# A change to a kernel

A Trainium2 kernel in raw Bass. Each change is traced through the code before it is run; then its result is given, and at the end why.

## The inputs

From the reference program:

~~~python
D_MODEL = 1024
BATCH = 1
SEQ = 512
DEPTH = 2
N_A_LAYERS = DEPTH // 2
N_B_LAYERS = DEPTH - N_A_LAYERS
D_FF = 4 * D_MODEL
NORM_EPS = 1e-6
M_HEADS = 4
M_V_DIM = D_MODEL // M_HEADS
M_QK_DIM = M_V_DIM // 2
M_CHUNK = 64
GATE_SOFTCAP = 15.0
M_QK_COLS = M_HEADS * M_QK_DIM
M_PROJ = 2 * M_QK_COLS + 2 * D_MODEL + 2 * M_HEADS
A_HEADS = 8
A_HEAD_DIM = D_MODEL // (2 * A_HEADS)
A_V_DIM = 2 * A_HEAD_DIM
Q_BLOCK = 128
ROPE_THETA = 10000.0
kernel_name = 'yoco_mlstm_diffattn_hybrid'
_drawn_inputs = setup_inputs
def setup_inputs(seed: int = 0) -> dict:
    key = jax.random.key(seed)
    ks = jax.random.split(key, 16)
    f32 = jnp.float32
    nrm = jax.random.normal
    x = nrm(ks[0], (BATCH, SEQ, D_MODEL), f32)
    positions = jnp.broadcast_to(jnp.arange(SEQ, dtype=jnp.int32)[None, :], (BATCH, SEQ))
    norm_g = 1.0 + 0.02 * nrm(ks[1], (DEPTH, 4, D_MODEL), f32)
    a_w_in = nrm(ks[2], (N_A_LAYERS, D_MODEL, M_PROJ), f32) * D_MODEL ** -0.5
    ig_b = 0.1 * nrm(ks[3], (N_A_LAYERS, M_HEADS), f32)
    fg_b = jnp.linspace(3.0, 6.0, M_HEADS, dtype=f32)[None, :] + 0.1 * nrm(ks[4], (N_A_LAYERS, M_HEADS), f32)
    a_b_gates = jnp.concatenate([ig_b, fg_b], axis=-1)
    a_g_head = 1.0 + 0.02 * nrm(ks[5], (N_A_LAYERS, D_MODEL), f32)
    a_w_out = nrm(ks[6], (N_A_LAYERS, D_MODEL, D_MODEL), f32) * D_MODEL ** -0.5
    kv_norm_g = 1.0 + 0.02 * nrm(ks[7], (D_MODEL,), f32)
    w_kv = nrm(ks[8], (D_MODEL, 2 * D_MODEL), f32) * D_MODEL ** -0.5
    b_w_q = nrm(ks[9], (N_B_LAYERS, D_MODEL, D_MODEL), f32) * D_MODEL ** -0.5
    b_lam = 0.1 * nrm(ks[10], (N_B_LAYERS, 4, A_HEAD_DIM), f32)
    b_g_head = 1.0 + 0.02 * nrm(ks[11], (N_B_LAYERS, D_MODEL), f32)
    b_w_out = nrm(ks[12], (N_B_LAYERS, D_MODEL, D_MODEL), f32) * D_MODEL ** -0.5
    mlp_w_up = nrm(ks[13], (DEPTH, D_MODEL, D_FF), f32) * D_MODEL ** -0.5
    mlp_w_down = nrm(ks[14], (DEPTH, D_FF, D_MODEL), f32) * D_FF ** -0.5
    return {'x': x, 'positions': positions, 'norm_g': norm_g,
            'a_w_in': a_w_in, 'a_b_gates': a_b_gates, 'a_g_head': a_g_head, 'a_w_out': a_w_out,
            'kv_norm_g': kv_norm_g, 'w_kv': w_kv,
            'b_w_q': b_w_q, 'b_lam': b_lam, 'b_g_head': b_g_head, 'b_w_out': b_w_out,
            'mlp_w_up': mlp_w_up, 'mlp_w_down': mlp_w_down}
def setup_inputs(seed=0):
    import zlib
    import numpy as np
    out = dict(_drawn_inputs(seed))
    spreads = {}
    factors = {'a_g_head': 3.498, 'kv_norm_g': 4.651, 'b_g_head': 5.397}
    for name, (base, spread) in spreads.items():
        noise = np.random.default_rng([zlib.crc32(name.encode()), seed]).standard_normal(out[name].shape)
        drawn = base * np.exp(spread * noise) if base else spread * noise
        out[name] = __import__('jax').numpy.asarray(drawn.astype(out[name].dtype))
    for name, factor in factors.items():
        out[name] = (out[name] * factor).astype(out[name].dtype)
    return out
~~~

## The kernel

This version passes the check below. Parts that the changes do not touch are left out, as marked.

~~~python
import math
from contextlib import ExitStack
import numpy as np
import concourse.bass as bass
from concourse import mybir
F32 = mybir.dt.float32
F32R = mybir.dt.float32r
I32 = mybir.dt.int32
ALU = mybir.AluOpType
ACT = mybir.ActivationFunctionType
AX = mybir.AxisListType
P = 128
SEQ, D_MODEL, D_FF = 512, 1024, 4096
T = SEQ // P
C = D_MODEL // P
COLS = 512
UC = 4
EPS = 1e-6
MASKED = -1e30
M_HEADS, M_V, M_QK = 4, 256, 128
CAP = 15.0
VW = M_V + 2
BLK = T * (T + 1) // 2
A_HEADS, A_DIM = 8, 64
# ... lines 25 to 27 left out
U_Q2, U_K2, U_V2, U_OUT2, U_UP2, U_DOWN2, UNITS = 48, 52, 56, 60, 64, 80, 96
G_QK, G_V, G_O, G_OUT, G_UP, G_DOWN = 0, 2, 4, 6, 8, 16
G_Q2, G_K2, G_V2, G_OUT2, G_UP2, G_DOWN2 = 18, 20, 22, 24, 26, 34
UPG = D_FF // COLS
DU = 16
KU = D_FF // (UC * P)
TURN_X0, TURN_YM, TURN_X1, TURN_X2, TURN_YA, TURN_X3 = range(6)
# ... lines 35 to 38 left out
def trunk(nc, x, positions, norm_g, a_w_in, a_b_gates, a_g_head, a_w_out, kv_norm_g, w_kv, b_w_q,
# ... lines 40 to 48 left out
    with ExitStack() as ctx:
# ... lines 50 to 60 left out
        wraw = place("wraw", [P, 2, UC, COLS], F32)
        whi = place("whi", [P, 2, UC, COLS], F32R)
        wlo = place("wlo", [P, 2, UC, COLS], F32R)
        KB = 1024
        ra = at[0]
        at[0] += 32 * KB
        act_hi = place("act_hi", [P, C, SEQ], F32R, ra)
# ... lines 68 to 71 left out
        o_nat = place("o_nat", [P, T, D_MODEL], F32, ra)
        probs = place("probs", [P, 2, 2, SEQ], F32, ra + 16 * KB)
# ... lines 74 to 100 left out
        e_row = place("e_row", [M_HEADS, SEQ], F32, rg + 12 * KB)
        junk_m = place("junk_m", [P, M_V], F32, rg + 10 * KB)
# ... lines 103 to 108 left out
        roped = place("roped", [P, T, COLS], F32, re)
        relu_t = place("relu_t", [P, 2, COLS], F32, re)
# ... lines 111 to 114 left out
        scr_a = place("scr_a", [P, COLS], F32, rs)
        scr_b = place("scr_b", [P, COLS], F32, rs + 2 * KB)
# ... lines 117 to 122 left out
        junk = place("junk", [P, COLS], F32)
# ... lines 124 to 153 left out
        acol = place("acol", [P, 2 * T, M_HEADS], F32)
        den = place("den", [P, T, M_HEADS], F32)
        den2 = place("den2", [P, T, M_HEADS], F32)
        mss = place("mss", [P, T, M_HEADS], F32)
        mfac = place("mfac", [P, T, M_HEADS], F32)
# ... lines 159 to 161 left out
        linv = place("linv", [P, 2, 2, 4], F32, mv_end + 704)
        oss = place("oss", [P, T, A_HEADS], F32)
        orms = place("orms", [P, T, A_HEADS], F32)
        epsc = place("epsc", [P, 1], F32)
        assert at[0] <= nc.sbuf_usable_end, at[0]
        ps = ctx.enter_context(nc.psum_tensor("ps", [P, 8, COLS], F32))
# ... lines 168 to 186 left out
        acol_turned, acol_ready = sem("acol_turned"), sem("acol_ready")
# ... lines 188 to 192 left out
        linv_ready, e2_scaled = sem("linv_ready"), sem("e2_scaled")
        av_done, av_sq, av_evac = sem("av_done"), sem("av_sq"), sem("av_evac")
        mvar_ready, mstd_ready = sem("mvar_ready"), sem("mstd_ready")
# ... lines 196 to 203 left out
        o_done, o_copied, ovar_ready, ostd_ready = sem("o_done"), sem("o_copied"), sem("ovar_ready"), sem("ostd_ready")
        o_squared, o_summed = sem("o_squared"), sem("o_summed")
# ... lines 206 to 221 left out
        def gain_col(u):
            for last, col in ((U_OUT, 0), (U_UP, GC_AHEAD), (U_DOWN, 8 * 2), (U_K2, 8 * 4), (U_OUT2, GC_KV),
# ... lines 224 to 226 left out
        steps = [(J, tuple(range(h, h + n))) for J, n in ((3, 1), (2, 1), (1, 2), (0, 2)) for h in range(0, A_HEADS, n)]
        def last_step(q, b):
            return next(i for i, (J, heads) in enumerate(steps) if J == T - 1 - q and 4 * b + 3 in heads)
        halves = [(q, b) for q in range(T) for b in range(2)]
# ... lines 231 to 235 left out
        def _(sp):
# ... lines 237 to 240 left out
            def short_stage(u0, w, col0, groups):
                for g in range(groups):
                    for s in range(2):
                        load(u0 + 2 * g + s, s, w[:, UC * s:UC * s + UC, col0 + g * COLS:col0 + (g + 1) * COLS])
            def mlp(layer, u_up, u_down):
                w1, w2 = w_up[layer], w_down[layer]
                with sp.Fori(0, UPG) as g:
                    for s in range(2):
                        load(g * 2 + (u_up + s), s, w1[:, UC * s:UC * s + UC, bass.ds(g * COLS, COLS)])
                load_gpost(2 * layer + 1, layer, 3)
                for n in range(2):
                    with sp.Fori(0, KU // 2) as j:
                        for s in range(2):
                            load(j * 2 + (u_down + KU * n + s), s,
                                 w2[:, bass.ds(j * (2 * UC) + UC * s, UC), n * COLS:(n + 1) * COLS])
            def load_gpost(n, layer, i):
                if n:
                    sp.wait_ge(nat_ready, T * (TURN_X1, TURN_X2, TURN_X3)[n - 1] + T)
                sp.dma_start(gpost[:], norm_g[layer, i:i + 1, :].to_broadcast([P, D_MODEL])).then_inc(gpost_in, 16)
# ... lines 260 to 265 left out
            load(0, 0, w_in[:, 0:UC, 0:COLS])
            for t in range(2, T):
                sp.dma_start(x_sb[:, t], x_rows[t]).then_inc(x_in[t], 16)
            load(1, 1, w_in[:, UC:2 * UC, 0:COLS])
# ... lines 270 to 273 left out
            sp.dma_start(inv[:], inv_freq.to_broadcast([P, HALF])).then_inc(pos_in, 16)
            short_stage(U_QK + 2, w_in, COLS, 1)
# ... lines 276 to 278 left out
            sp.dma_start(lam_in[:], b_lam.rearrange("l a d -> l (a d)").to_broadcast([P, 4 * A_DIM])).then_inc(lam_in_s, 16)
# ... lines 280 to 285 left out
            short_stage(U_OUT2, w_out2, 0, 2)
# ... lines 287 to 292 left out
        def _(pool):
# ... lines 294 to 299 left out
            pool.wait_ge(consts_ready, 3)
            g.affine_select(out=sel[:], in_=sel[:], compare_op=ALU.not_equal, fill=1.0, base=0,
                            pattern=[[-1, M_HEADS], [0, P]], channel_multiplier=1).then_inc(consts_ready, 1)
            g.memset(scr_a[:, 0:2 * P], 0.0).then_inc(consts_ready, 1)
            pool.wait_ge(consts_ready, 5)
            g.affine_select(out=scr_a[:, 0:P], in_=scr_a[:, 0:P], compare_op=ALU.is_ge, fill=MASKED, base=0,
                            pattern=[[1, P]], channel_multiplier=-1).then_inc(consts_ready, 1)
            g.affine_select(out=scr_a[:, P:2 * P], in_=scr_a[:, P:2 * P], compare_op=ALU.is_ge, fill=MASKED, base=0,
                            pattern=[[-1, P]], channel_multiplier=1).then_inc(consts_ready, 1)
            def lo_part(u, s):
                pool.wait_ge(whi_ready, u + 1)
                g.tensor_tensor(wlo[:, s], wraw[:, s], whi[:, s].bitcast(F32), ALU.subtract).then_inc(weights_ready, 1)
            with pool.Fori(0, U_OUT2 // 2) as j:
# ... lines 313 to 327 stand in the diff
        @block.scalar
        def _(act):
            a = nc.scalar
            own = [0]
            def done(ins):
                own[0] += 1
                ins.then_inc(act_self, 1)
                act.wait_ge(act_self, own[0])
            def w_hi(u):
                s = u % 2
                if u < UNITS:
                    if is_gained(u):
                        act.wait_ge(gained, n_gained(u))
# ... lines 341 to 344 left out
                    a.activation(whi[:, s], wraw[:, s], ACT.Copy).then_inc(whi_ready, 1)
            def w_hi_at(j, u0, s):
# ... lines 347 to 353 left out
                a.activation(whi[:, s], wraw[:, s], ACT.Copy).then_inc(whi_ready, 1)
            def w_hi_chunk(u, k):
                act.wait_ge(gained, n_gained(u))
                act.wait_ge(unit_used, u - 1)
                ins = a.activation(whi[:, u % 2, k], wraw[:, u % 2, k], ACT.Copy)
                if k == UC - 1:
                    ins.then_inc(whi_ready, 1)
            def tile_hi(turn, t, dst):
                n = order[turn].index(t)
                for j in range(2):
                    act.wait_ge(turned, T * turn + n + 1)
                    a.activation(dst[:, 4 * j:4 * j + 4, P * t:P * t + P],
                                 ps[:, turn_banks[n][j]].rearrange("p (c k) -> p c k", c=4), ACT.Copy).then_inc(acts_hi, 1)
            def x_squares(t, first):
# ... lines 368 to 370 left out
                a.activation(rmsx[:, t:t + 1], ssx[:, t:t + 1], ACT.Sqrt, scale=1.0 / D_MODEL,
                             bias=epsc[:, 0:1]).then_inc(rmsx_ready, 1)
            def first_squares(n, G):
                for t in range(T):
                    wait_bank(act, G, t)
                    a.activation(junk[:], ps[:, t], ACT.Square, accum_out=ssq[:, t, 0:1]).then_inc(sq0, 1)
                    act.wait_ge(sq0, T * n + t + 1)
            def norm_root(n, G, t, mlp):
                wait_bank(act, G + 1, t)
                a.activation(junk[:], ps[:, 4 + t], ACT.Square, accum_out=ssq[:, t, 1:2]).then_inc(sq1, 1)
                act.wait_ge(sq1, T * n + t + 1)
                act.wait_ge(bias0_ready, T * n + t + 1)
                a.activation(rms[:, t:t + 1], ssq[:, t, 1:2], ACT.Sqrt,
                             scale=rx4[:, t:t + 1] if mlp else 1.0 / D_MODEL,
                             bias=bias0[:, t:t + 1]).then_inc(rms_ready, 1)
            def norm_and_turn(n, G, mlp, turn, u_next):
                for t in range(3):
                    norm_root(n, G, t, mlp)
                tile_hi(turn, 0, act_hi)
                tile_hi(turn, 1, act_hi)
                norm_root(n, G, 3, mlp)
                tile_hi(turn, 2, act_hi)
                if turn == TURN_X2:
                    w_hi(u_next + 1)
                tile_hi(turn, 3, act_hi)
                if turn != TURN_X2:
                    w_hi(u_next + 1)
                x_stats(turn)
            def x_stats(turn):
                for t in range(T):
                    act.wait_ge(nat_ready, T * turn + t + 1)
                    x_squares(t, False)
            act.wait_ge(eps_ready, 1)
# ... lines 404 to 411 stand in the diff
            w_hi(1)
            tile_hi(TURN_X0, 2, act_hi)
            tile_hi(TURN_X0, 3, act_hi)
            act.wait_ge(consts_ready, 7)
            a.activation(ident_r[:], ident[:], ACT.Copy).then_inc(consts_r_ready, 1)
            a.activation(sel_r[:], sel[:], ACT.Copy).then_inc(consts_r_ready, 1)
            a.activation(mask_st[:], scr_a[:, 0:P], ACT.Copy).then_inc(consts_r_ready, 1)
            a.activation(mask_ts[:], scr_a[:, P:2 * P], ACT.Copy).then_inc(consts_r_ready, 1)
            act.wait_ge(gw_scaled, 1)
            a.activation(wg_hi[:], wg_raw[:], ACT.Copy).then_inc(gw_hi, 1)
            w_hi(2)
            w_hi(3)
            for h in range(M_HEADS):
                wait_bank(act, G_QK, h)
                a.activation(mq_hi[:, h], ps[:, h], ACT.Copy).then_inc(m_hi, 1)
            act.wait_ge(gates_done, 1)
            act.wait_ge(gw_ready, 2)
            a.activation(g_raw[:], ps[0:8, 4], ACT.Tanh, scale=1.0 / CAP, bias=gate_b15[:, 0:1]).then_inc(tanh_ready, 1)
            act.wait_ge(f_rows_in, 16)
            done(a.activation(e_row[:], f_raw[:], ACT.Exp, scale=-CAP))
            a.activation(sp_row[:], e_row[:], ACT.Ln, bias=1.0).then_inc(sp_ready, 1)
            w_hi(4)
            act.wait_ge(mneg_ready, 1)
            a.activation(e_row[:], b_row[:], ACT.Exp).then_inc(e_ready, 1)
            act.wait_ge(rows_ready, 1)
            a.activation(r_hi[:], r_row[:], ACT.Copy).then_inc(r_hi_ready, 1)
            w_hi(5)
            for h in range(M_HEADS):
                wait_bank(act, G_QK + 1, h)
                a.activation(mk_hi[:, h], ps[:, 4 + h], ACT.Copy, scale=M_QK ** -0.5).then_inc(m_hi, 1)
# ... lines 442 to 445 left out
            for g in range(2):
                w_hi(U_V + 2 * g + 2)
                w_hi(U_V + 2 * g + 3)
                for t in range(T):
                    wait_bank(act, G_V + g, t)
                    a.activation(mv_hi[:, t, 2 * g:2 * g + 2, 0:M_V],
                                 ps[:, 4 * g + t].rearrange("p (h e) -> p h e", h=2), ACT.Copy).then_inc(m_hi, 1)
            def o_gate(g):
                for t in range(T):
                    wait_bank(act, G_O + g, t)
                    a.activation(y_nat[:, t, g * COLS:(g + 1) * COLS], ps[:, 4 * g + t], ACT.Sigmoid).then_inc(sig_ready, 1)
            def head_decay(h, k):
# ... lines 458 to 461 left out
                b, o = divmod(KSTART[k], COLS)
                a.activation(decay[:, h % 2, KSTART[k]:KSTART[k] + w], ps[:, b, o:o + w], ACT.Exp,
                             bias=acol[:, k, h:h + 1]).then_inc(decay_ready, 1)
            def head_hi(h, k):
                act.wait_ge(p_ready, T * h + k + 1)
                if h >= 2:
                    act.wait_ge(av_done, T * (h - 1))
                sl = slice(KSTART[k], KSTART[k] + P * (T - k))
                a.activation(p_hi[:, h % 2, sl], decay[:, h % 2, sl], ACT.Copy).then_inc(p_hi_ready, 1)
            def head_squares(h, J):
                n = T * h + J
                act.wait_ge(av_done, n + 1)
                if n:
                    act.wait_ge(av_sq, n)
# ... lines 476 to 482 stand in the diff
            w_hi(U_OUT)
            act.wait_ge(acol_ready, 1)
            for h in range(M_HEADS):
                for k in range(T):
                    head_decay(h, k)
                if h == 0:
                    o_gate(1)
                    w_hi(U_OUT + 1)
                for k in range(T):
                    if h:
                        head_squares(h - 1, k)
                    head_hi(h, k)
            done(a.activation(rms[:, 0:1], epsc[:], ACT.Sqrt))
            for k in range(T):
                head_squares(M_HEADS - 1, k)
                if k == 0:
                    heads_root(0, slice(0, M_HEADS - 1))
            heads_root(1, slice(M_HEADS - 1, M_HEADS))
            for t in range(T):
                tile_hi(TURN_YM, t, act_hi)
# ... lines 503 to 507 left out
            def mlp(layer, u_up, u_down, G_up, G_down, n_post):
# ... lines 509 to 518 left out
                def down_part(j, n, s):
# ... lines 520 to 523 left out
                    a.activation(act_hi[:, 4 * s:4 * s + 4], src, ACT.Copy).then_inc(down_hi, 1)
# ... lines 525 to 551 left out
            def rope_hi(G):
                dst = q_hi if G < G_K2 else k_hi
                for t in range(T):
                    act.wait_ge(rope_turned, 4 * (G - G_Q2) + t + 1)
                    a.activation(dst[:, 4 * (G % 2):4 * (G % 2) + 4, P * t:P * t + P],
                                 ps[:, 4 * (G % 2) + t].rearrange("p (h k) -> p h k", h=4), ACT.Copy).then_inc(qk_hi, 1)
# ... lines 558 to 563 left out
            def v_part(g):
                for t in range(T):
                    wait_bank(act, G_V2 + g, t)
                    a.activation(v_hi[:, t, g * COLS:(g + 1) * COLS], ps[:, 4 * g + t], ACT.Copy,
                                 scale=rx[:, t:t + 1]).then_inc(v_hi_s, 1)
# ... lines 569 to 572 left out
            w_hi(U_OUT2)
            def exps(i):
                J, heads = steps[i]
                n = P * (J + 1)
                act.wait_ge(max_ready, i + 1)
                if i >= 2:
                    act.wait_ge(diff_ready, i - 1)
                for m in range(2):
                    for a_ in range(len(heads)):
                        cut = slice(n * a_, n * a_ + n)
                        ins = a.activation(probs[:, i % 2, m, cut], ps[:, 2 * (i % 2) + m, cut], ACT.Exp, scale=A_DIM ** -0.5,
                                           bias=nmax[:, i % 2, m, a_:a_ + 1], accum_out=lsum[:, i % 2, m, a_:a_ + 1])
                ins.then_inc(exp_ready, 1)
            def scale_second(i):
                J, heads = steps[i]
# ... lines 588 to 598 stand in the diff
                act.wait_ge(pt_done, i + 1)
                if i >= 2:
                    act.wait_ge(o_done, i - 1)
                a.activation(pt_hi[:, i % 2, 0:n], ps[:, 4 + i % 2, 0:n], ACT.Copy).then_inc(pt_hi_s, 1)
            def copy_o(q, b):
                act.wait_ge(o_done, last_step(q, b) + 1)
                a.activation(o_nat[:, T - 1 - q, b * COLS:(b + 1) * COLS], ps[:, 6 + b], ACT.Copy).then_inc(o_copied, 1)
            def o_roots(n, t0, t1):
                act.wait_ge(ovar_ready, n + 1)
                a.activation(orms[:, t0:t1], oss[:, t0:t1], ACT.Sqrt, scale=1.0 / (2 * A_DIM),
                             bias=epsc[:, 0:1]).then_inc(ostd_ready, 1)
            exps(0)
            for i in range(len(steps) + 1):
                if i == 1:
                    v_part(1)
                if i >= 1:
                    pt_split(i - 1)
                if 7 <= i < 7 + UC:
                    w_hi_chunk(U_OUT2 + 1, i - 7)
# ... lines 618 to 624 stand in the diff
                if i + 1 == len(steps):
                    done(a.activation(rms[:, 0:1], epsc[:], ACT.Sqrt))
            o_roots(0, 1, T)
            copy_o(T - 1, 1)
            tile_hi(TURN_YA, 1, q_hi)
            tile_hi(TURN_YA, 3, q_hi)
            o_roots(1, 0, 1)
            tile_hi(TURN_YA, 2, q_hi)
            tile_hi(TURN_YA, 0, q_hi)
            w_hi(U_OUT2 + 2)
            w_hi(U_OUT2 + 3)
            first_squares(2, G_OUT2)
# ... lines 637 to 642 left out
        def _(dve):
            v = nc.vector
            own = [0]
            def done(ins):
                own[0] += 1
                ins.then_inc(dve_self, 1)
                dve.wait_ge(dve_self, own[0])
            def f32(ap):
                return ap.bitcast(F32)
            def tile_lo(turn, t, hi, lo):
                for j in range(2):
                    n = order[turn].index(t)
                    dve.wait_ge(acts_hi, 2 * (T * turn + n) + j + 1)
                    cut = (slice(None), slice(4 * j, 4 * j + 4), slice(P * t, P * t + P))
                    v.tensor_tensor(lo[cut], ps[:, turn_banks[n][j]].rearrange("p (c k) -> p c k", c=4), f32(hi[cut]),
# ... lines 658 to 668 left out
            def gain_chunk(u, k):
                c = gain_col(u) + k
                ins = v.tensor_scalar(wraw[:, u % 2, k], wraw[:, u % 2, k], gcols[:, c:c + 1], None, ALU.mult)
                if k == UC - 1:
                    ins.then_inc(gained, 1)
            def x_scale(n, t, last=False):
                dve.wait_ge(rmsx_ready, T * n + t + 1)
                ins = v.reciprocal(rx[:, t:t + 1], rmsx[:, t:t + 1])
                if last:
                    ins.then_inc(rx_ready, 1)
                else:
                    done(ins)
            def post_first(n, mlp):
                dve.wait_ge(gpost_in, 16 * (n + 1))
                for t in range(T):
                    dve.wait_ge(sq0, T * n + t + 1)
                    v.tensor_scalar(bias0[:, t:t + 1], ssq[:, t, 0:1], rx4[:, t:t + 1] if mlp else 1.0 / D_MODEL, EPS,
                                    ALU.mult, ALU.add).then_inc(bias0_ready, 1)
                    done(v.tensor_tensor(yg[:, t, 0:COLS], ps[:, t], gpost[:, 0:COLS], ALU.mult))
            def post_tile(n, t, mlp):
                dve.wait_ge(sq1, T * n + t + 1)
                done(v.tensor_tensor(yg[:, t, COLS:2 * COLS], ps[:, 4 + t], gpost[:, COLS:2 * COLS], ALU.mult))
                dve.wait_ge(rms_ready, T * n + t + 1)
                done(v.reciprocal(fac[:, t:t + 1], rms[:, t:t + 1]))
                if mlp:
                    done(v.tensor_tensor(fac[:, t:t + 1], fac[:, t:t + 1], rx2[:, t:t + 1], ALU.mult))
                v.scalar_tensor_tensor(out=x_sb[:, t], in0=yg[:, t], scalar=fac[:, t:t + 1], in1=x_sb[:, t],
                                       op0=ALU.mult, op1=ALU.add).then_inc(nat_ready, 1)
            def norm_and_turn(n, mlp, turn, u_next):
                for t in range(3):
                    post_tile(n, t, mlp)
                tile_lo(turn, 0, act_hi, act_lo)
                tile_lo(turn, 1, act_hi, act_lo)
# ... lines 702 to 704 left out
                tile_lo(turn, 2, act_hi, act_lo)
                if turn != TURN_X2:
                    gain(u_next + 1)
                tile_lo(turn, 3, act_hi, act_lo)
            v.memset(epsc[:], EPS).then_inc(eps_ready, 1)
# ... lines 710 to 712 left out
            for t in range(T):
                x_scale(0, t)
                v.tensor_scalar(y_nat[:, t], x_sb[:, t], rx[:, t:t + 1], None, ALU.mult).then_inc(nat_ready, 1)
                if t == 1:
                    gain(0)
                    tile_lo(TURN_X0, 0, act_hi, act_lo)
                    tile_lo(TURN_X0, 1, act_hi, act_lo)
            gain(1)
            tile_lo(TURN_X0, 2, act_hi, act_lo)
            tile_lo(TURN_X0, 3, act_hi, act_lo)
            dve.wait_ge(gate_in, 32)
            for c in range(C):
                ins = v.tensor_scalar(wg_raw[:, c], wg_raw[:, c], gcols[:, c:c + 1], None, ALU.mult)
            ins.then_inc(gw_scaled, 1)
            v.memset(f32(mv_hi[:, :, :, M_V:VW]), 1.0).then_inc(ones_ready, 1)
            v.tensor_scalar(gcols[:, GC_BHEAD:GC_BHEAD + 8], gcols[:, GC_BHEAD:GC_BHEAD + 8], 1.0 - LAM_INIT, None,
                            ALU.mult).then_inc(gcols_ready, 1)
            dve.wait_ge(gw_hi, 1)
            v.tensor_tensor(wg_lo[:], wg_raw[:], f32(wg_hi[:]), ALU.subtract).then_inc(gw_ready, 1)
            v.tensor_scalar(gate_b15[:], gate_b[:], 1.0 / CAP, None, ALU.mult).then_inc(gw_ready, 1)
# ... lines 733 to 740 left out
            for J in range(T):
                done(v.tensor_tensor_scan(blk(b_row, J), blk(sp_row, J), blk(sp_row, J), 0.0, ALU.add, ALU.max))
            done(v.scalar_tensor_tensor(out=a_row[:], in0=g_raw[0:M_HEADS, :], scalar=CAP, in1=b_row[:], op0=ALU.mult,
                                        op1=ALU.add))
# ... lines 745 to 747 left out
            done(v.memset(dcum[:], 0.0))
            for J in range(T):
                last = P * J + P - 1
                done(v.tensor_tensor_scan(blk(m_row, J), blk(a_row, J), blk(a_row, J), carry[:, J:J + 1], ALU.max, ALU.max))
                if J + 1 < T:
                    done(v.tensor_tensor(carry[:, J + 1:J + 2], m_row[:, last:last + 1], b_row[:, last:last + 1], ALU.subtract))
                    for k in range(J + 1):
                        done(v.tensor_tensor(dcum[:, k, J + 1:J + 2], dcum[:, k, J:J + 1], b_row[:, last:last + 1], ALU.add))
            for k in range(T):
                for J in range(k, T):
                    o = KSTART[k] + P * (J - k)
                    done(v.tensor_scalar(r_row[:, o:o + P], blk(m_row, J), dcum[:, k, J:J + 1], -1.0, ALU.add, ALU.mult))
# ... lines 760 to 766 stand in the diff
                dve.wait_ge(m_hi, M_HEADS + h + 1)
                v.scalar_tensor_tensor(out=mk_lo[:, h], in0=ps[:, 4 + h], scalar=M_QK ** -0.5, in1=f32(mk_hi[:, h]),
# ... lines 769 to 774 stand in the diff
                done(v.tensor_scalar(ang[:, 0, t], inv[:], pos_f[:, t:t + 1], None, ALU.mult))
            MAGIC = 1.5 * 2.0 ** 23
            for m in range(2):
                done(v.tensor_scalar(turns[:, m], ang[:, 0], 1.0 / (2 * math.pi), 0.25 * m, ALU.mult, ALU.add))
            done(v.tensor_scalar(turns[:], turns[:], MAGIC, None, ALU.add))
            done(v.tensor_scalar(turns[:], turns[:], MAGIC, None, ALU.subtract))
            done(v.tensor_copy(ang[:, 1], ang[:, 0]))
            for part in TWO_PI:
                done(v.scalar_tensor_tensor(out=ang[:], in0=turns[:], scalar=-part, in1=ang[:], op0=ALU.mult, op1=ALU.add))
            done(v.tensor_scalar(ang[:, 1], ang[:, 1], math.pi / 2, None, ALU.add))
            v.tensor_scalar(ang[:], ang[:], 3.1415925, -3.1415925, ALU.min, ALU.max).then_inc(ang_ready, 1)
            dve.wait_ge(lam_in_s, 16)
            for m in range(2):
                done(v.tensor_tensor(lam_pr[:, m], lam_in[:, 2 * m], lam_in[:, 2 * m + 1], ALU.mult))
            v.tensor_reduce(lam_s[:], lam_pr[:], AX.X, ALU.add).then_inc(lams_ready, 1)
            dve.wait_ge(lame_ready, 1)
            done(v.memset(lam2[:], 1.0))
            done(v.scalar_tensor_tensor(out=lam2[:, 1:2], in0=lam_e[:, 1:2], scalar=-LAM_INIT, in1=lam_e[:, 0:1],
                                        op0=ALU.add, op1=ALU.subtract))
            dve.wait_ge(trig_ready, 1)
            for g in range(2):
                gain(U_V + 2 * g + 2)
                gain(U_V + 2 * g + 3)
                for t in range(T):
                    dve.wait_ge(m_hi, 2 * M_HEADS + T * g + t + 1)
                    v.tensor_tensor(mv_lo[:, t, 2 * g:2 * g + 2, 0:M_V], ps[:, 4 * g + t].rearrange("p (h e) -> p h e", h=2),
                                    f32(mv_hi[:, t, 2 * g:2 * g + 2, 0:M_V]), ALU.subtract).then_inc(m_evac, 1)
            for u in range(U_O + 2, U_O + 6):
                gain(u)
            def head_product(h, k):
                sl = slice(KSTART[k], KSTART[k] + P * (T - k))
                dve.wait_ge(decay_ready, T * h + k + 1)
                dve.wait_ge(s_done, T * h + T)
                b, o = divmod(KSTART[k], COLS)
                v.tensor_tensor(decay[:, h % 2, sl], decay[:, h % 2, sl], ps[:, 3 + b, o:o + P * (T - k)],
                                ALU.mult).then_inc(p_ready, 1)
            def head_lo(h, k):
                sl = slice(KSTART[k], KSTART[k] + P * (T - k))
# ... lines 813 to 815 left out
            def head_out(h, J):
# ... lines 817 to 819 left out
                sl = slice(h * M_V, (h + 1) * M_V)
                v.tensor_copy(den[:, J, h:h + 1], ps[:, 6 + J % 2, M_V:M_V + 1])
                v.tensor_tensor(y_nat[:, J, sl], y_nat[:, J, sl], ps[:, 6 + J % 2, 0:M_V], ALU.mult).then_inc(av_evac, 1)
            for h in range(M_HEADS):
                for k in range(T):
                    head_product(h, k)
                    if h and k % 2 == 0:
                        head_out(h - 1, k // 2)
                for k in range(T):
                    head_lo(h, k)
                    if h and k % 2 == 0:
                        head_out(h - 1, 2 + k // 2)
# ... lines 832 to 847 stand in the diff
            heads_var(slice(0, M_HEADS - 1))
            for t in range(T):
                head_out(M_HEADS - 1, t)
                if t == 0:
                    heads_scale(0, slice(0, M_HEADS - 1))
                if t < T - 1:
                    for h in range(M_HEADS - 1):
                        y_scale(t, h)
            heads_var(slice(M_HEADS - 1, M_HEADS))
            for h in range(M_HEADS - 1):
                y_scale(T - 1, h)
            heads_scale(1, slice(M_HEADS - 1, M_HEADS))
            for t in range(T):
                y_scale(t, M_HEADS - 1).then_inc(nat_ready, 1)
                if t:
                    tile_lo(TURN_YM, t - 1, act_hi, act_lo)
            tile_lo(TURN_YM, T - 1, act_hi, act_lo)
# ... lines 865 to 869 left out
            def mlp(layer, u_up, u_down, n_norm, n_post):
# ... lines 871 to 873 left out
                done(v.tensor_tensor(rx2[:], rx[:], rx[:], ALU.mult))
                done(v.scalar_tensor_tensor(out=rx4[:], in0=rx2[:], scalar=1.0 / D_MODEL, in1=rx2[:], op0=ALU.mult,
                                            op1=ALU.mult))
                def squares(i, g2):
                    for b in range(4):
# ... lines 879 to 881 left out
                        v.tensor_tensor(dst, relu_t[:, b % 2], ps[:, 4 * g2 + b], ALU.mult).then_inc(up_evac, 1)
                def down_part(j, n, s):
                    dve.wait_ge(down_hi, j * 2 + (DU * layer + KU * n + s + 1))
                    src = u_sq[:, 4 * s:4 * s + 4] if isinstance(j, int) and j == 0 else u_sq[:, bass.ds(j * 8 + 4 * s, 4)]
                    v.tensor_tensor(act_lo[:, 4 * s:4 * s + 4], src, f32(act_hi[:, 4 * s:4 * s + 4]),
# ... lines 887 to 918 left out
            for t in range(T):
                done(v.tensor_scalar(trig[:, :, t], trig[:, :, t], rx[:, t:t + 1], None, ALU.mult))
            def rotate(G):
                for t in range(T):
# ... lines 923 to 932 left out
                    v.tensor_tensor(scr_a[:].rearrange("p (m d) -> p m d", d=HALF),
                                    ps[:, 4 * (G % 2) + t].rearrange("p (m d) -> p m d", d=HALF),
                                    cos.to_broadcast([P, 16, HALF]), ALU.mult).then_inc(dve_self, 1)
                    v.tensor_tensor(tb[:, :, 0], src[:, :, 1], sin.to_broadcast([P, 8, HALF]), ALU.mult).then_inc(dve_self, 1)
                    v.tensor_tensor(tb[:, :, 1], src[:, :, 0], sin.to_broadcast([P, 8, HALF]), ALU.mult).then_inc(dve_self, 1)
# ... lines 938 to 940 left out
                    v.tensor_tensor(dst[:, :, 1], ta[:, :, 1], tb[:, :, 1], ALU.add).then_inc(rope_ready, 1)
                    dve.wait_ge(rope_ready, 4 * (G - G_Q2) + t + 1)
                    own[0] -= 1
            def rope_lo(G):
                hi, lo = (q_hi, q_lo) if G < G_K2 else (k_hi, k_lo)
                for t in range(T):
                    dve.wait_ge(qk_hi, 4 * (G - G_Q2) + t + 1)
                    hs = slice(4 * (G % 2), 4 * (G % 2) + 4)
                    v.tensor_tensor(lo[:, hs, P * t:P * t + P], ps[:, 4 * (G % 2) + t].rearrange("p (h k) -> p h k", h=4),
                                    f32(hi[:, hs, P * t:P * t + P]), ALU.subtract).then_inc(qk_ready, 1)
# ... lines 951 to 956 left out
            def v_part(g):
                for t in range(T):
                    dve.wait_ge(v_hi_s, T * g + t + 1)
                    sl = slice(g * COLS, (g + 1) * COLS)
                    v.scalar_tensor_tensor(out=v_lo[:, t, sl], in0=ps[:, 4 * g + t], scalar=rx[:, t:t + 1],
                                           in1=f32(v_hi[:, t, sl]), op0=ALU.mult, op1=ALU.subtract).then_inc(v_ready, 1)
            v_part(0)
            gain(U_OUT2)
            def maxima(i):
                J, heads = steps[i]
                n, nh, s = P * (J + 1), len(heads), i % 2
# ... lines 968 to 970 left out
                v.tensor_scalar(nmax[:, s, :, 0:nh], smax[:, s, :, 0:nh], -(A_DIM ** -0.5), None, ALU.mult).then_inc(max_ready, 1)
            def inverse_sums(i):
                nh, s = len(steps[i][1]), i % 2
                dve.wait_ge(exp_ready, i + 1)
                done(v.reciprocal(linv[:, s, :, 0:nh], lsum[:, s, :, 0:nh]))
                v.tensor_tensor(linv[:, s, :, 0:nh], linv[:, s, :, 0:nh],
                                lam2[:].rearrange("p (m a) -> p m a", a=1).to_broadcast([P, 2, nh]), ALU.mult).then_inc(linv_ready, 1)
            def difference(i):
                J, heads = steps[i]
                n, s = P * (J + 1), i % 2
                dve.wait_ge(e2_scaled, i + 1)
                if i >= 2:
                    dve.wait_ge(pt_done, i - 1)
                for a in range(len(heads)):
                    cut = slice(n * a, n * a + n)
                    ins = v.scalar_tensor_tensor(out=pdiff[:, s, cut], in0=probs[:, s, 0, cut], scalar=linv[:, s, 0, a:a + 1],
                                                 in1=probs[:, s, 1, cut], op0=ALU.mult, op1=ALU.add)
                ins.then_inc(diff_ready, 1)
            def pt_split(i):
                J, heads = steps[i]
                n = P * (J + 1) * len(heads)
# ... lines 992 to 994 left out
            def o_sums(q, b):
                dve.wait_ge(o_squared, 2 * q + b + 1)
                v.tensor_reduce(oss[:, T - 1 - q, 4 * b:4 * b + 4], junk[:].rearrange("p (h e) -> p h e", h=4), AX.X,
                                ALU.add).then_inc(o_summed, 1)
            def o_scale(n, tiles):
                dve.wait_ge(ostd_ready, n + 1)
                for t in tiles:
                    done(v.reciprocal(oss[:, t], orms[:, t]))
                    heads = o_nat[:, t].rearrange("p (h e) -> p h e", h=A_HEADS)
                    v.tensor_tensor(heads, heads, oss[:, t].rearrange("p (h a) -> p h a", a=1).to_broadcast(
                        [P, A_HEADS, 2 * A_DIM]), ALU.mult).then_inc(nat_ready, 1)
            maxima(0)
            for i in range(len(steps) + 1):
                if i < len(steps):
                    inverse_sums(i)
                if i == 1:
                    v_part(1)
                if i + 1 < len(steps):
                    maxima(i + 1)
                if i >= 1:
                    pt_split(i - 1)
                if i < len(steps):
                    difference(i)
                if i == 3:
                    dve.wait_ge(raw_loaded[1], 16 * (U_OUT2 // 2 + 1))
                if 3 <= i < 3 + UC:
                    gain_chunk(U_OUT2 + 1, i - 3)
                for q, b in halves[:-3]:
                    if last_step(q, b) + 5 + b == i:
                        o_sums(q, b)
            o_sums(T - 2, 1)
            dve.wait_ge(o_summed, 6)
            v.engine_nop().then_inc(ovar_ready, 1)
            o_scale(0, order[TURN_YA][:2])
            o_sums(T - 1, 0)
            tile_lo(TURN_YA, 1, q_hi, q_lo)
            o_scale(0, order[TURN_YA][2:3])
            o_sums(T - 1, 1)
            dve.wait_ge(o_summed, 8)
            v.engine_nop().then_inc(ovar_ready, 1)
            tile_lo(TURN_YA, 3, q_hi, q_lo)
            o_scale(1, order[TURN_YA][3:])
            tile_lo(TURN_YA, 2, q_hi, q_lo)
            tile_lo(TURN_YA, 0, q_hi, q_lo)
            gain(U_OUT2 + 2)
            gain(U_OUT2 + 3)
# ... lines 1041 to 1047 left out
        def _(pe):
# ... lines 1049 to 1052 left out
            def unit(u, s, bank0, acts, weights_still, first, last, bank_wait=None, tiles=range(T), hook=None):
                pe.wait_ge(weights_ready, u + 1)
                for n, b in enumerate(tiles):
# ... lines 1056 to 1059 left out
                    for k in range(UC):
                        cut = slice(P * b, P * b + P)
                        if weights_still:
                            mm = three(ps[:, bank0 + b], whi[:, s, k, cut], wlo[:, s, k, cut], acts[0][:, k], acts[1][:, k],
                                       first and k == 0, last and k == UC - 1)
                        else:
                            mm = three(ps[:, bank0 + b], acts[0][:, k, cut], acts[1][:, k, cut], whi[:, s, k], wlo[:, s, k],
# ... lines 1067 to 1070 left out
            def group(u, g2, acts, weights_still, bank_wait=None, between=None, hook=None):
                for s in range(2):
                    part = tuple(t[:, UC * s:UC * s + UC] for t in acts)
                    unit(u + s, s, 4 * g2, part, weights_still, s == 0, s == 1, bank_wait if s == 0 else None,
# ... lines 1075 to 1077 left out
            def turn_tile(n, src, t):
# ... lines 1079 to 1083 left out
                if n == TURN_YA and i == 2:
                    pe.wait_ge(o_copied, 2 * T)
# ... lines 1086 to 1094 left out
            def turn_then_still(n, src, u, acts, first_turned):
                ops = ((whi, acts[0]), (whi, acts[1]), (wlo, acts[0]))
                def part(s, banks, cols, first=False, stop=False, which=(0, 1, 2)):
# ... lines 1098 to 1108 left out
                half = slice(0, 2 * P)
                pe.wait_ge(whi_ready, u + 1)
                wait_tile(n, 1, 0)
                part(0, (0, 1), half, first=True, which=(0, 1))
# ... lines 1113 to 1115 left out
                part(0, (0, 1), half, which=(2,))
                wait_tile(n, 1, 1)
                part(0, (2, 3), half, first=True)
                wait_tile(n, 3, 0)
                part(0, range(T), slice(2 * P, SEQ)).then_inc(unit_used, 1)
                pe.wait_ge(weights_ready, u + 2)
                wait_tile(n, 3, 1)
                part(1, range(T), slice(0, SEQ), stop=True).then_inc(unit_used, 1)
            def turn_then_moving(n, src, u, acts, first_turned, hook=None):
# ... lines 1125 to 1127 left out
                for s in range(2):
                    part = tuple(t[:, UC * s:UC * s + UC] for t in acts)
                    pe.wait_ge(weights_ready, u + s + 1)
                    for i, t in enumerate(range(T) if s else tiles):
                        wait_tile(n, t, 1 if i == 1 and t > 1 else s)
                        for k in range(UC):
                            cut = slice(P * t, P * t + P)
                            mm = three(ps[:, t], part[0][:, k, cut], part[1][:, k, cut], whi[:, s, k], wlo[:, s, k],
# ... lines 1136 to 1141 left out
            acts = (act_hi, act_lo)
# ... lines 1143 to 1146 left out
            turn_then_still(TURN_X0, y_nat, U_QK, acts, 0)
            pe.wait_ge(gw_ready, 1)
            for c in range(C):
                mm = three(ps[0:8, 4], wg_hi[:, c], wg_lo[:, c], act_hi[:, c], act_lo[:, c], c == 0, c == C - 1)
# ... lines 1151 to 1156 left out
            for t in range(T, 2 * T):
                mm = pe.transpose(ps[:, 3, M_HEADS * t:M_HEADS * (t + 1)], e_row[:, P * (t - T):P * (t - T) + P],
                                  ident[0:M_HEADS, 0:M_HEADS])
            mm.then_inc(acol_turned, 1)
            def v_bank(b):
                if b == 3:
                    pe.wait_ge(acol_ready, 1)
# ... lines 1164 to 1166 left out
            def head_rows(h):
                for k in range(T):
                    b, o = divmod(KSTART[k], COLS)
# ... lines 1170 to 1175 left out
                    sl = slice(KSTART[k], KSTART[k] + w)
# ... lines 1177 to 1179 left out
            def head_scores(h):
                for k in range(T):
                    b, o = divmod(KSTART[k], COLS)
# ... lines 1183 to 1188 left out
            def head_values(h):
                for J in range(T):
# ... lines 1191 to 1196 left out
                    for k in range(J + 1):
# ... lines 1198 to 1202 left out
                        mm = pe.matmul(bank[:, 0:M_V], hi, mv_lo[:, k, h, 0:M_V], start=False, stop=(k == J))
# ... lines 1204 to 1244 left out
            def scores(i):
                J, heads = steps[i]
# ... lines 1247 to 1251 left out
                qs = slice(P * J, P * J + P)
                for a, h in enumerate(heads):
                    for part, (a_, b_) in enumerate(((q_hi, k_hi), (q_hi, k_lo), (q_lo, k_hi))):
                        for m in range(2):
                            row = slice(A_DIM * m, A_DIM * m + A_DIM)
                            pe.matmul(ps[:, 2 * (i % 2) + m, n * a:n * a + n], a_[row, h, qs], b_[row, h, 0:n],
                                      start=(part == 0), stop=False)
# ... lines 1259 to 1262 left out
            def turn_diff(i):
                J, heads = steps[i]
# ... lines 1265 to 1269 left out
                for k in range(len(heads) * (J + 1)):
                    mm = pe.transpose(ps[:, 4 + i % 2, P * k:P * k + P], pdiff[:, i % 2, P * k:P * k + P], ident[:])
                mm.then_inc(pt_done, 1)
            def values(i):
                J, heads = steps[i]
# ... lines 1275 to 1277 left out
                if heads[0] % 4 == 0 and J < T - 1:
                    pe.wait_ge(o_copied, 2 * (T - 1 - J) - 1 + heads[0] // 4)
                for a, h in enumerate(heads):
                    out_ = ps[:, 6 + h // 4, P * (h % 4):P * (h % 4) + P]
                    hs = slice(P * h, P * h + P)
                    for k in range(J + 1):
                        c = P * (a * (J + 1) + k)
                        mm = three(out_, pt_hi[:, i % 2, c:c + P], pt_lo[:, i % 2, c:c + P], v_hi[:, k, hs], v_lo[:, k, hs],
# ... lines 1286 to 1294 left out
            for i in range(len(steps) + 2):
                if 1 <= i <= len(steps):
                    turn_diff(i - 1)
                if i + 2 < len(steps):
# ... lines 1299 to 1301 left out
            turn_then_moving(TURN_YA, o_nat, U_OUT2, (q_hi, q_lo), 0)
            group(U_OUT2 + 2, 1, (q_hi, q_lo), False, hook=lambda: turn_two(TURN_X3))
# ... lines 1304 to 1318 left out
~~~

## The check

Each version is built for the chip and then run in the instruction-level simulator with its race detector on. The run must end, and the outputs must be finite and agree with the reference within bounds. A version can fail by a data race, a semaphore race, a deadlock, NaN or inf, wrong values, a read of memory that it has not written, or a refusal by the build. The simulator fills memory that was never written with NaN and refuses most reads of bytes that still belong to an earlier tile.

## Change 1, to the kernel above

~~~diff
--- before.py
+++ after.py
@@ -313,15 +313,30 @@
                 for s in range(2):
                     lo_part(j * 2 + s, s)
             lo_part(U_OUT2, 0)
-            for q in range(T):
-                for b in range(2):
-                    pool.wait_ge(o_copied, 2 * q + b + 1)
-                    if q or b:
-                        pool.wait_ge(o_summed, 2 * q + b)
-                    part = o_nat[:, T - 1 - q, b * COLS:(b + 1) * COLS]
-                    g.tensor_tensor(junk[:], part, part, ALU.mult).then_inc(o_squared, 1)
-                    if q == 0 and b == 0:
-                        lo_part(U_OUT2 + 1, 1)
+            def o_squares(q, b):
+                pool.wait_ge(o_copied, 2 * q + b + 1)
+                if q or b:
+                    pool.wait_ge(o_summed, 2 * q + b)
+                part = o_nat[:, T - 1 - q, b * COLS:(b + 1) * COLS]
+                g.tensor_tensor(junk[:], part, part, ALU.mult).then_inc(o_squared, 1)
+            def scale_second(i):
+                J, heads = steps[i]
+                n = P * (J + 1)
+                part = probs[:, i % 2, 1, 0:n * len(heads)].rearrange("p (a k) -> p a k", k=n)
+                by = linv[:, i % 2, 1, 0:len(heads)].rearrange("p (a k) -> p a k", k=1)
+                pool.wait_ge(linv_ready, i + 1)
+                g.tensor_tensor(part, part, by.to_broadcast([P, len(heads), n]), ALU.mult).then_inc(e2_scaled, 1)
+            for i, (J, heads) in enumerate(steps):
+                if len(heads) > 1:
+                    scale_second(i)
+                for q, b in halves:
+                    if last_step(q, b) + 3 == i:
+                        o_squares(q, b)
+                        if q == 0 and b == 0:
+                            lo_part(U_OUT2 + 1, 1)
+            for q, b in halves:
+                if last_step(q, b) + 3 >= len(steps):
+                    o_squares(q, b)
             with pool.Fori(U_OUT2 // 2 + 1, UNITS // 2) as j:
                 for s in range(2):
                     lo_part(j * 2 + s, s)
@@ -404,8 +419,8 @@
             done(a.activation(rms[:, 0:1], epsc[:], ACT.Sqrt))
             x_squares(0, True)
             x_squares(1, True)
+            tile_hi(TURN_X0, 0, act_hi)
             w_hi(0)
-            tile_hi(TURN_X0, 0, act_hi)
             tile_hi(TURN_X0, 1, act_hi)
             x_squares(2, True)
             x_squares(3, True)
@@ -476,7 +491,7 @@
                 a.activation(junk_m[:], ps[:, 6 + J % 2, 0:M_V], ACT.Square, accum_out=mss[:, J, h:h + 1]).then_inc(av_sq, 1)
             def heads_root(n, hs):
                 act.wait_ge(mvar_ready, n + 1)
-                a.activation(mfac[:, :, hs], mss[:, :, hs], ACT.Sqrt, scale=1.0 / M_V, bias=epsc[:, 0:1]).then_inc(mstd_ready, 1)
+                a.activation(mfac[:, :, hs], mss[:, :, hs], ACT.Sqrt, scale=1.0 / M_V).then_inc(mstd_ready, 1)
             w_hi(U_O + 2)
             w_hi(U_O + 3)
             o_gate(0)
@@ -588,11 +603,8 @@
                 n = P * (J + 1)
                 act.wait_ge(linv_ready, i + 1)
                 act.wait_ge(exp_ready, i + 1)
-                for a_ in range(len(heads)):
-                    cut = slice(n * a_, n * a_ + n)
-                    ins = a.activation(probs[:, i % 2, 1, cut], probs[:, i % 2, 1, cut], ACT.Copy,
-                                       scale=linv[:, i % 2, 1, a_:a_ + 1])
-                ins.then_inc(e2_scaled, 1)
+                a.activation(probs[:, i % 2, 1, 0:n], probs[:, i % 2, 1, 0:n], ACT.Copy,
+                             scale=linv[:, i % 2, 1, 0:1]).then_inc(e2_scaled, 1)
             def pt_split(i):
                 J, heads = steps[i]
                 n = P * (J + 1) * len(heads)
@@ -618,7 +630,7 @@
                 for q, b in halves:
                     if last_step(q, b) + 3 == i:
                         copy_o(q, b)
-                if i < len(steps):
+                if i < len(steps) and len(steps[i][1]) == 1:
                     scale_second(i)
                 if i + 1 < len(steps):
                     exps(i + 1)
@@ -760,7 +772,6 @@
             v.tensor_tensor(b_row[:], b_row[:], m_row[:], ALU.subtract).then_inc(mneg_ready, 1)
             v.engine_nop().then_inc(rows_ready, 1)
             dve.wait_ge(e_ready, 1)
-            done(v.tensor_scalar(e_row[:], e_row[:], 3e38, None, ALU.min))
             dve.wait_ge(r_hi_ready, 1)
             v.tensor_tensor(r_lo[:], r_row[:], f32(r_hi[:]), ALU.subtract).then_inc(rows_ready, 1)
             for h in range(M_HEADS):
@@ -769,6 +780,8 @@
                                        op0=ALU.mult, op1=ALU.subtract).then_inc(m_evac, 1)
             dve.wait_ge(acol_turned, 1)
             v.tensor_copy(acol[:], ps[:, 3, 0:2 * T * M_HEADS].rearrange("p (t h) -> p t h", h=M_HEADS)).then_inc(acol_ready, 1)
+            dve.wait_ge(acol_ready, 1)
+            done(v.tensor_tensor(acol[:, T:2 * T], acol[:, T:2 * T], acol[:, T:2 * T], ALU.mult))
             dve.wait_ge(pos_in, 32)
             done(v.tensor_copy(pos_f[:], pos_i[:]))
             for t in range(T):
@@ -832,16 +845,13 @@
             def heads_var(hs):
                 dve.wait_ge(av_evac, T * hs.stop)
                 dve.wait_ge(av_sq, T * hs.stop)
-                done(v.scalar_tensor_tensor(out=den2[:, :, hs], in0=den[:, :, hs], scalar=-1.0, in1=den[:, :, hs],
-                                            op0=ALU.mult, op1=ALU.max))
+                done(v.tensor_tensor(den2[:, :, hs], den[:, :, hs], den[:, :, hs], ALU.mult))
                 done(v.tensor_tensor(den2[:, :, hs], den2[:, :, hs], acol[:, T:2 * T, hs], ALU.max))
-                done(v.reciprocal(den[:, :, hs], den2[:, :, hs]))
-                done(v.tensor_tensor(mss[:, :, hs], mss[:, :, hs], den[:, :, hs], ALU.mult))
-                v.tensor_tensor(mss[:, :, hs], mss[:, :, hs], den[:, :, hs], ALU.mult).then_inc(mvar_ready, 1)
+                v.scalar_tensor_tensor(out=mss[:, :, hs], in0=den2[:, :, hs], scalar=M_V * EPS, in1=mss[:, :, hs],
+                                       op0=ALU.mult, op1=ALU.add).then_inc(mvar_ready, 1)
             def heads_scale(n, hs):
                 dve.wait_ge(mstd_ready, n + 1)
                 done(v.reciprocal(den2[:, :, hs], mfac[:, :, hs]))
-                done(v.tensor_tensor(den2[:, :, hs], den2[:, :, hs], den[:, :, hs], ALU.mult))
             def y_scale(t, h):
                 sl = slice(h * M_V, (h + 1) * M_V)
                 return v.tensor_scalar(y_nat[:, t, sl], y_nat[:, t, sl], den2[:, t, h:h + 1], None, ALU.mult)
~~~

### Trace

1. Hunks in diff order.
   - Pool: the plain `o_squares` loop becomes a loop over `steps` that also runs a new `scale_second(i)` for steps of more than one head. It touches `probs`, `linv`, `junk`, `o_nat`, `linv_ready`, `e2_scaled`, `o_copied`, `o_summed`, `o_squared`.
   - Scalar: `tile_hi(TURN_X0, 0, act_hi)` moves ahead of `w_hi(0)`.
   - Scalar: `heads_root` loses its `bias=epsc`.
   - Scalar: `scale_second` shrinks to one head.
   - Scalar: the call is guarded by `len(steps[i][1]) == 1`.
   - Vector: the clamp of `e_row` to 3e38 is removed.
   - Vector: `acol[:, T:2 * T]` is squared in place.
   - Vector: `heads_var` and `heads_scale` are rewritten over `den`, `den2`, `mss`, `mfac`.

2. Step table. `steps` gives J=3 with one head at i=0..7, J=2 with one head at 8..15, J=1 with pairs at 16..19, J=0 with pairs at 20..23, so 24 steps. Scalar scales i=0..15 and Pool i=16..23. `last_step(q, b)` is 3, 7, 11, 15, 17, 19, 21, 23 for (0,0), (0,1), (1,0), (1,1), (2,0), (2,1), (3,0), (3,1).

3. Is the Pool multiply legal and ordered? Its operands are SBUF F32: `part` is [128, 2, n] and `by` is [128, 2, 1] broadcast, with n=256 or 128, inside the 512 columns. GpSimd touches no PSUM here. `pool.wait_ge(linv_ready, i + 1)` follows Vector's `dve.wait_ge(exp_ready, i + 1)`, so the exponentials are covered. Overwriting `probs` at i+2 waits for `diff_ready` i+1, and that difference waits for `e2_scaled` i+1. `linv` of the same slot is rewritten only after Vector passed that difference. This data flow is ordered.

4. Do two incrementers of `e2_scaled` make a semaphore race? Pool's first increment, for i=16, follows `linv_ready` 17. Vector issues `inverse_sums(16)` after `difference(15)`, which waited for `e2_scaled` 16, all of Scalar's increments. The suspicion closes there.

5. Can the Pool queue, which is now shared by both jobs, stall? Its order comes from `last_step(q, b) + 3 == i`:
   - i=6: squares (0,0), then `lo_part(U_OUT2 + 1, 1)`
   - i=10: squares (0,1)
   - i=14: squares (1,0)
   - i=16, 17: scale
   - i=18: scale, then squares (1,1)
   - i=19: scale
   - i=20: scale, then squares (2,0)
   - i=21: scale
   - i=22: scale, then squares (2,1)
   - i=23: scale, then the remaining squares.
   Each squares call past the first waits `pool.wait_ge(o_summed, 2 * q + b)`.

6. When does Vector produce `o_summed`? `if last_step(q, b) + 5 + b == i: o_sums(q, b)` over `halves[:-3]`, the first five halves: (0,0) at 8, (0,1) at 13, (1,0) at 16, (1,1) at 15+5+1=21, (2,0) at 22. In each iteration this comes after `difference(i)`.

7. First trips. Squares (0,1) needs `o_summed` 1, given at Vector iteration 8, where `difference(8)` depends on Scalar only. Squares (1,0) needs 2, given at iteration 13. Both close. `lo_part(U_OUT2 + 1, 1)` waits for `whi_ready`, met by Scalar's chunks at i=7..10, before any scaling depends on Pool.

8. Middle trip. Pool scale 16 releases `difference(16)`, after which Vector runs `o_sums(1,0)`, and `o_summed` becomes 3. Pool squares (1,1) at i=18 needs `o_summed` 3, which is there, and `o_copied` 4 from Scalar iteration 18. That copy needs `o_done` 16, from values(15), which does not depend on scale 19. It passes, and scales 19 and 20 follow, leaving `e2_scaled` at 21.

9. Next trip. After scale 20, Pool meets squares (2,0): `o_copied` 5 and `o_summed` 4. The fourth `o_summed` increment is `o_sums(1, 1)` at Vector iteration 21. Before it in that iteration stands `difference(21)`, whose first wait is `dve.wait_ge(e2_scaled, i + 1)`, that is 22. The 22nd increment is step 21's scaling. Step 21 has two heads, so `len(steps[i][1]) == 1` keeps Scalar from doing it, and only Pool's `scale_second(21)` can. That instruction is after squares (2,0) in Pool's program.

10. Could another increment break this? Printed `o_summed` increments are only in `o_sums`, and the calls outside the loop, starting with `o_sums(T - 2, 1)`, come after iteration 24. Printed `e2_scaled` increments are the two `scale_second` bodies: 16 from Scalar plus Pool's 16..20, giving 21. A wait on an engine holds the instructions behind it in that stream. The cycle is Pool on `o_summed` 4, Vector on `e2_scaled` 22. Each waits for the other on every schedule.

11. Moving `tile_hi(TURN_X0, 0)`: could it cycle with `whi_ready`? Vector writes `y_nat` tile 0 with `nat_ready` before `gain(0)`. In `turn_then_still`, `pe.wait_ge(whi_ready, u + 1)` stands after lines 1098-1108, which are left out. The printed lines show no need for `w_hi(0)` before tile 0 is turned, and `acts_hi` still rises in tile order. No fault is shown.

12. Removed clamp: can `e_row` overflow, or its square? `e_row` is exp(`b_row` − `m_row`), and the running max includes 15·tanh + b, so the exponent is at most 15. The square stays below about 1.1e13. The PE wait before the transpose of `e_row` is in the left-out lines. The `rows_ready` increment from `r_lo` still follows `e_ready`.

13. Squaring `acol`: Vector waits for its own `acol_ready` before the in-place write, and writes rows 4..7 of the second dim, while Scalar's decay bias reads `acol[:, k]` with k<4. The bytes are disjoint. `done` counts itself, so one fewer or one more moves no printed constant.

14. The head norm: the old factor is 1/(den·sqrt(mss/(den²·256) + EPS)), with den the clamped magnitude. The new one is 1/sqrt((mss + 256·EPS·den²)/256), the same value. `den2` is max(den², e²), matching the squared `acol`. The argument is positive because e² is. `heads_root` without a bias uses the default, as the printed `ACT.Exp, scale=-CAP` does. `mss` is read after `av_sq` and handed over by `mvar_ready`. No fault there.

15. Weighing: the algebra, the accesses and the semaphore sharing hold. The Pool order puts squares (2,0) before scale 21, while the sum it needs is behind `difference(21)`. This is certain and is met before any output. The forecast is a run that never ends, with Pool and Vector waiting on each other in step 21 of the attention.

Verdict before the run: it deadlocks (chance of passing: 3 in 100).

### Result

The version deadlocked.

~~~text
DeadlockException: Deadlock detected!
simulate(): machine quiescent with 8 timeline(s) still parked — deadlock:
  Core 0: DVE waits for PL, PL waits for DVE.
  The program has branches, so an instruction said to be still to come may never run.
  Core 0: DVE is stuck at I-3427 (EventSemaphore, just before kernel.py:996): e2_scaled (Sem157) is 21 and must be >= 22. PL I-485 (TensorTensor, kernel.py:328) would add 1, but comes 1 instruction after I-483, where PL is stuck; 2 more instructions would add to it.
  Core 0: PL is stuck at I-483 (TensorTensor, kernel.py:321): o_summed (Sem189) is 3 and must be >= 4. DVE I-3431 (TensorReduce, kernel.py:1007) would add 1, but comes 3 instructions after I-3427, where DVE is stuck; 4 more instructions would add to it.
  Core 0: ACT is stuck at I-1555 (EventSemaphore, just before kernel.py:614): pt_done (Sem181) is 21 and must be >= 22. PE I-7717 (Matmult, kernel.py:1281) would add 1, but comes 2 instructions after I-7715, where PE is stuck; 2 more instructions would add to it.
  Core 0: SP is stuck at I-9193 (FusedRegOps, just before kernel.py:240): weights_ready (Sem113) is 62 and must be >= 63. PL I-509 (TensorTensor, kernel.py:311) would add 1, but comes 13 instructions after I-483, where PL is stuck; 1 more instruction would add to it.
  Core 0: PE is stuck at I-7715 (EventSemaphore, just before kernel.py:1281): diff_ready (Sem180) is 21 and must be >= 22. DVE I-3429 (TensorScalarPtr, kernel.py:996) would add 1, but comes 2 instructions afte
~~~

## Trying a fix

Step 9 found it: DVE I-3427 is `difference(21)` wanting `e2_scaled` 22 with 21; PL I-483 is squares (2,0) wanting `o_summed` 4 with 3. Dropping `+ b` puts `o_sums(1, 1)` at iteration 20, needing only Pool's scale 20, already done; Pool keeps its new work.

~~~diff
--- before.py
+++ after.py
@@ -1031,5 +1031,5 @@
                     gain_chunk(U_OUT2 + 1, i - 3)
                 for q, b in halves[:-3]:
-                    if last_step(q, b) + 5 + b == i:
+                    if last_step(q, b) + 5 == i:
                         o_sums(q, b)
             o_sums(T - 2, 1)
~~~

Vector sums at iterations 8, 12, 16, 20, 22. The fourth needs squares (1,1), which Pool issues at 18, and follows scale 20, which Pool issues before squares (2,0). The fifth follows scale 22, which precedes squares (2,1). Iteration 12 needs squares (0,1), issued at 10. Counts and buffers are unchanged. The remaining risk is a fault in code after step 21, which the deadlock hid, or wrong values from the head norm. Chance of passing: 90 in 100.

The patched version passed the check.

The patched version passes, so the cycle is cured; the head norm and moved `tile_hi` passed with it, neither tested alone, and no chip ran it. "needing only Pool's scale 20" is false: `o_sums(1, 1)` also waits for `o_squared` 4, which Pool's squares (1,1) at step 18 give. Two sums wait one Vector iteration earlier. By the printed waits, raising Pool's two `+ 3` tests to 4 would break this cycle too; that was not run.

## Why change 1 failed

The rule comes from the code and the message: an engine's instructions behind an unmet wait do not issue.

The same `+ 5 + b` stood in the kernel before the change. There Scalar did every scaling and Pool none, so no wait on `e2_scaled` needed a Pool increment.

A chip would hang as well: the waits are unsatisfiable in program order, which the Trainium skill's page on debugging hangs lists as a cause.

The trace in hindsight. The verdict was right. Step 9 decided it, resting on the tables of steps 5 and 6 and the count in step 10; these hold. Step 7 is loose where it says that `difference(8)` depends on Scalar only: it also waits for `pt_done` from PE, but not for a Pool scaling, so its conclusion stands. Step 11 rested partly on left-out lines, and step 14 took the default bias from another printed call. The patched version passed with only the `o_sums` placement altered, so the check accepts the moved `tile_hi`, the removed clamp, the squared `acol`, the norm algebra and the shared `e2_scaled`. No second fault showed.

To carry over. When work moves into another engine's in-order stream that already holds waits, walk both streams step by step and check that no wait placed before the new work depends on an instruction that waits for that same work or stands behind such a wait in its own stream.
